# A change to a kernel

A Trainium2 kernel in raw Bass. Each change is traced through the code before it is run; then its result is given, and at the end why.

## The inputs

From the reference program:

~~~python
D_MODEL = 1024
BATCH = 1
SEQ = 2048
DEPTH = 1
DEC_BATCH = 1
DEC_SEQ = 32
PAST_LEN = 1024
CHUNK = 64
MIX_WIDTH = D_MODEL
SB_WIDTH = MIX_WIDTH // 2
SB_HEAD_DIM = 64
SB_HEADS = SB_WIDTH // SB_HEAD_DIM
POOL_WIDTH = MIX_WIDTH - SB_WIDTH
POOL_WINDOWS = (2, 4, 8, 16)
POOL_GROUPS = len(POOL_WINDOWS)
POOL_GC = POOL_WIDTH // POOL_GROUPS
POOL_HIST = max(POOL_WINDOWS) - 1
IN_WIDTH = 3 * SB_WIDTH + POOL_WIDTH
D_FF = -(-8 * D_MODEL // (3 * 256)) * 256
Q_BLOCK = 128
ALPHA = (2 * DEPTH) ** 0.25
BETA = (8 * DEPTH) ** -0.25
LN_EPS = 1e-5
kernel_name = "stickbreak_pool_hybrid_stream_step"
_drawn_inputs = setup_inputs
def setup_inputs(seed: int = 0) -> dict:
    key = jax.random.key(seed)
    ks = jax.random.split(key, 16)
    f32 = jnp.float32
    nrm = lambda k_, s: jax.random.normal(k_, s, f32)
    col_scale = jnp.concatenate([jnp.ones((2 * SB_WIDTH,), f32), jnp.full((SB_WIDTH,), BETA, f32),
                                 jnp.ones((POOL_WIDTH,), f32)])
    return {
        "x_prompt": nrm(ks[0], (BATCH, SEQ, D_MODEL)),
        "x_sample": nrm(ks[1], (DEC_BATCH, DEC_SEQ, D_MODEL)),
        "cache_k": nrm(ks[2], (DEC_BATCH, PAST_LEN, SB_HEADS, SB_HEAD_DIM)),
        "cache_v": nrm(ks[3], (DEC_BATCH, PAST_LEN, SB_HEADS, SB_HEAD_DIM)) * BETA,
        "state_pool": nrm(ks[4], (DEC_BATCH, POOL_HIST, POOL_WIDTH)),
        "w_in": nrm(ks[5], (D_MODEL, IN_WIDTH)) * (D_MODEL ** -0.5) * col_scale[None, :],
        "pool_w": nrm(ks[6], (POOL_GROUPS, POOL_GC, POOL_GC)) * (POOL_GC ** -0.5),
        "pool_scale": 1.0 + 0.02 * nrm(ks[7], (POOL_WIDTH,)),
        "w_out": nrm(ks[8], (MIX_WIDTH, D_MODEL)) * (MIX_WIDTH ** -0.5) * BETA,
        "ln1_g": 1.0 + 0.02 * nrm(ks[9], (D_MODEL,)),
        "ln1_b": 0.02 * nrm(ks[10], (D_MODEL,)),
        "w_gate": nrm(ks[11], (D_MODEL, D_FF)) * (D_MODEL ** -0.5),
        "w_up": nrm(ks[12], (D_MODEL, D_FF)) * (D_MODEL ** -0.5) * BETA,
        "w_down": nrm(ks[13], (D_FF, D_MODEL)) * (D_FF ** -0.5) * BETA,
        "ln2_g": 1.0 + 0.02 * nrm(ks[14], (D_MODEL,)),
        "ln2_b": 0.02 * nrm(ks[15], (D_MODEL,)),
    }
def setup_inputs(seed=0):
    import zlib
    import numpy as np
    out = dict(_drawn_inputs(seed))
    spreads = {}
    factors = {'cache_k': 20.968,
     'pool_scale': 22.05,
     'ln1_g': 2.813,
     'ln1_b': 2.873,
     'ln2_g': 8.238,
     'ln2_b': 8.231,
     'cache_v': 4.312}
    for name, (base, spread) in spreads.items():
        noise = np.random.default_rng([zlib.crc32(name.encode()), seed]).standard_normal(out[name].shape)
        drawn = base * np.exp(spread * noise) if base else spread * noise
        out[name] = __import__('jax').numpy.asarray(drawn.astype(out[name].dtype))
    for name, factor in factors.items():
        out[name] = (out[name] * factor).astype(out[name].dtype)
    return out
~~~

## The kernel

This version passes the check below. Parts that the changes do not touch are left out, as marked.

~~~python
from collections import namedtuple
from contextlib import ExitStack, contextmanager
import concourse.bass as bass
from concourse import mybir
F32 = mybir.dt.float32
F32R = mybir.dt.float32r
ALU = mybir.AluOpType
ACT = mybir.ActivationFunctionType
P = 128
D = 1024
KD = D // P
SEQ = 2048
DEC = 32
TOK = SEQ + DEC
# ... lines 15 to 18 left out
HEADS = 8
# ... lines 20 to 25 left out
ALPHA = 2.0 ** 0.25
# ... lines 27 to 29 left out
TB = 416
NB = TOK // TB
BLOCKS = 4
BT = 4
BW = BT * P
Item = namedtuple("Item", "block head chunk tile width first last sample macro size group")
def list_items():
    items, group = [], 0
# ... lines 38 to 50 left out
SAMPLE_BLOCK = 1
ITEMS = list_items()
N = len(ITEMS)
BASE = [next(n for n in range(N) if ITEMS[n].block == b) for b in range(BLOCKS)] + [N]
def r32(ap):
    return ap.bitcast(F32)
def build(nc, x_prompt, x_sample, cache_k, cache_v, state_pool, w_in, pool_w, pool_scale, w_out,
# ... lines 58 to 63 left out
    sp = state_pool.rearrange("a t c -> (a t) c")
# ... lines 65 to 73 left out
    kT_d = nc.dram_tensor("kT_scratch", [2, SBW, TOK], F32R).ap()
    kcT_d = nc.dram_tensor("kcT_scratch", [2, SBW, PAST], F32R).ap()
    mixT_d = nc.dram_tensor("mixT_scratch", [2, D, TOK], F32R).ap()
    vp_d = nc.dram_tensor("v_scratch", [HEADS, PT, P, 2 * HD], F32R).ap()
    vs_d = nc.dram_tensor("v_sample_scratch", [HEADS, DEC, 2 * HD], F32R).ap()
    vc_d = nc.dram_tensor("v_cache_scratch", [HEADS, CT, P, 2 * HD], F32R).ap()
    top = ExitStack()
    used = []
    def sem(n):
        used.append(nc.alloc_semaphore(name=n))
        return used[-1]
# ... lines 85 to 96 left out
    def sb(ctx, n, shape, dt=F32):
        return ctx.enter_context(nc.sbuf_tensor(n, shape, dt))
    with top:
        passed = nc.alloc_semaphore(name="passed")
        bank = [top.enter_context(nc.psum_tensor(f"bank{i}", [P, 512], F32)) for i in range(8)]
# ... lines 102 to 139 left out
def transpose_inputs(nc, sem, sb, passed, bank, ident, xp, xs, ck, cv, xT, kcT_d, vc_d):
    NX, NK = 4, 2
# ... lines 142 to 148 left out
        k_loaded = [sem(f"kc_loaded{u}") for u in range(NK)]
        v_loaded = [sem(f"vc_loaded{u}") for u in range(NK)]
        v_hi, v_lo = sem("vc_hi"), sem("vc_lo")
        stored = [sem(f"kc_stored{u}") for u in range(NK)]
        turned, hi_done, lo_done = sem("x_turned"), sem("x_hi"), sem("x_lo")
# ... lines 154 to 165 left out
                def load_x(t, u, times, rows):
                    sp.wait_ge(turned, t - NX + 1 + PRIME)
                    sp.sem_inc(passed, 1)
                    if rows == P:
                        sp.dma_start(xin[u][:], xp[bass.ds(t * P, P), :]).then_inc(x_loaded[u], 16)
                    else:
                        sp.dma_start(xin[u][0:DEC, :], xs).then_inc(x_loaded[u], 16)
# ... lines 173 to 184 left out
                def turn_x(t, u, times, rows):
                    pe.wait_ge(x_loaded[u], 16 * times + 16)
                    pe.wait_ge(lo_done, t - 1 + PRIME)
                    for k in range(KD):
                        m = pe.transpose(bank[2 * (u % 2) + k // 4][:, (k % 4) * P:(k % 4) * P + rows],
                                         xin[u][0:rows, k * P:(k + 1) * P], ident[0:rows, 0:rows])
                    m.then_inc(turned, 1)
# ... lines 192 to 260 left out
def project(nc, ctx, sem, sb, passed, bank, ident, xT, w_in, sp_in, pool_w, pool_scale,
# ... lines 262 to 276 left out
    pw = [sb(ctx, f"pw_{n}", [P, 4, P], F32R) for n in ("hi", "lo")]
# ... lines 278 to 292 left out
        sem(n) for n in ("d_done", "d_hi", "d_lo", "pooled_done", "pooled_out", "pooled_hi", "pooled_lo"))
# ... lines 294 to 307 left out
        lo, hi = b * TB, (b + 1) * TB
# ... lines 309 to 311 left out
    with nc.Block() as block:
# ... lines 313 to 380 left out
            def columns(n, u, scale):
                for b in range(NB):
                    act.wait_ge(mm_done, NB * n + b + 1 + PRIME)
                    act.activation(col[u][:, b * TB:(b + 1) * TB], bank[(NB * u + b) % 2][:, 0:TB],
                                   ACT.Copy, scale=scale).then_inc(col_done, 1)
# ... lines 386 to 539 left out
        def _(dve):
# ... lines 541 to 595 left out
            for j in range(U + 1):
# ... lines 597 to 604 left out
                if j < U:
# ... lines 606 to 610 left out
                    src = here
                    for lv in range(c + 1):
# ... lines 613 to 615 left out
                        src = dst
# ... lines 617 to 632 left out
                    dve.tensor_copy(tails[0:DEC, 1, :], bank[6][0:DEC, P:2 * P]).then_inc(hist_done, 1)
def stream(nc, ctx, sem, sb, passed, bank, ident, ident_r, mask_r, maskd_r, eps_t, qT_d, kT_d, kcT_d, vp_d, vs_d, vc_d,
# ... lines 635 to 641 stand in the diff
    PAIRS = FC // 2
# ... lines 643 to 648 stand in the diff
    lnv, rstd = sb(ctx, "lnv", [P, BT + 1]), sb(ctx, "rstd", [P, BT + 1])
    zero_t, zero_r = sb(ctx, "zero_t", [P, 1]), sb(ctx, "zero_r", [P, P], F32R)
    def twice(n, dims):
        lo = sb(ctx, n, [P, *dims], F32R)
        size = 4
        for x in dims:
            size *= x
# ... lines 656 to 661 stand in the diff
    room_end = nc.sbuf_base
    at = [0]
    def piece(n, dims, dt=F32R, rows=P):
        size = 4
        for x in dims:
            size *= x
        size = -(-size // 32) * 32
        at[0] += size
        assert at[0] <= ROOM
        return nc.alloc_sbuf_tensor_at(n, [rows, *dims], dt, offset=room_end - ROOM + at[0] - size)
    def again(n, dims, dt, rows=P):
        size = 4
        for d in dims:
# ... lines 675 to 681 stand in the diff
    aT = [[piece(f"aT{u}{j}", (BW,)) for j in range(2)] for u in range(2)]
    o_hi, o_lo = piece("o_hi", (BW,), F32R, HD), piece("o_lo", (BW,), F32R, HD)
    o_t = again("o_t", (BW,), F32, HD)
    at[0] = 0
    mixT = [piece(f"mixT{j}", (KD, XW)) for j in range(2)]
    wo = []
# ... lines 688 to 694 stand in the diff
        sem(f"a_{n}") for n in ("z", "beta", "rest", "left", "carry", "a", "turn", "aT_hi", "aT_lo", "av"))
    o_moved, o_sum, o_hi_done, o_lo_done, o_stored = (
        sem(f"o_{n}") for n in ("moved", "sum", "hi", "lo", "stored"))
    mixT_loaded, x_loaded, par_loaded = sem("mixT_loaded"), sem("x_loaded"), sem("par_loaded")
    wo_loaded = [sem(f"wo_loaded{u}") for u in range(2)]
    wo_hi, wo_lo, m_sums, m_added = (sem(n) for n in ("wo_hi", "wo_lo", "m_sums", "m_added"))
    bn, var, lnd, rs, centred, normed, shifted = (
        sem(f"n_{n}") for n in ("bn", "var", "ln", "rs", "centred", "normed", "shifted"))
    x_turned, x_hi, x_lo = (sem(f"x_{n}") for n in ("turned", "hi", "lo"))
# ... lines 704 to 706 left out
    gate_up, sig, silu, prod, h_hi, h_lo, down, summed = (
        sem(f"f_{n}") for n in ("gate_up", "sig", "silu", "prod", "h_hi", "h_lo", "down", "sum"))
    y_stored, filled = sem("y_stored"), sem("filled")
    GU_BANK, D_BANK, Z_BANK, T_BANK, O_BANK = 0, 2, 4, 6, 7
    z_ring = {b: [4, 5, 0, 1] if b == 0 else [4, 5] for b in range(BLOCKS)}
    t_ring = {b: [6, 2, 3] if b == 0 else [6] for b in range(BLOCKS)}
    z_at, z_prev, t_at, t_prev = [], [], [], []
    z_user, t_user = {}, {}
    for n, it in enumerate(ITEMS):
# ... lines 716 to 722 left out
    k_loads, v_loads, q_loads = [], [], []
    k_of, v_of, q_of = {}, {}, {}
    sample_items = [n for n in range(N) if ITEMS[n].sample]
    def add_load(loads, ring, n, head, last_user, issues):
        j = len(loads)
        old = loads[j - ring] if j >= ring else None
        part = head % 4 if ITEMS[n].sample else 3
        parts = 3 * sample_items.index(n) + part + 1 if part < 3 else None
        loads.append(Load(j % ring, old and old.item, old and old.parts, issues,
                          (old.done if old else 0) + 16 * issues, last_user, head, parts))
        return j
    for n, it in enumerate(ITEMS):
# ... lines 735 to 741 stand in the diff
    macro_of_k = {j: n for n, js in k_of.items() for j in js}
    macro_of_v = {j: n for n, js in v_of.items() for j in js}
    macro_of_q = {j: next(n for n in range(N) if ITEMS[n].group == g) for g, j in q_of.items()}
    group_last = {it.group: n for n, it in enumerate(ITEMS)}
    o_issues = [0]
    for g in sorted(group_last):
        o_issues.append(o_issues[-1] + 2)
    def columns(u):
        it = ITEMS[u]
        if it.sample:
            return slice(0, it.width)
        return slice((u - it.macro) * P if it.first else 0, BW)
    def opens_group(u):
        it = ITEMS[u]
        return it.first and u == it.macro
    def closes_group(u):
# ... lines 758 to 764 stand in the diff
        return acc_s[:, :] if t == BT else acc[b % 2][:, t, :]
    def rows_of(t):
        return SAMPLE_ROWS if t == BT else slice(0, P)
    def cols_of(t):
        return SAMPLE_COLS if t == BT else slice(t * P, t * P + P)
    LEAD, PIECES = 10, 10
    MIX_SUM, MIX_ADD = LEAD + 2, LEAD + 3
    def mix_count(b):
        return 4 * sum(tiles_of(a) for a in range(b))
# ... lines 774 to 777 left out
    M_STEPS = [norm_step(b) + tiles_of(b) + 1 for b in range(BLOCKS)]
    LN = [(1, 0), (1, 1), (2, 0), (1, 2), (2, 1), (1, 3), (2, 2), (2, 3)]
    ln_tiles = [sum(tiles_of(b) for _, b in LN[:i]) for i in range(len(LN) + 1)]
# ... lines 781 to 798 stand in the diff
        return bank[(GU_BANK if n == 0 else Z_BANK) + g]
    d_before = [2 * PAIRS * sum(tiles_of(a) for a in range(b)) for b in range(BLOCKS + 1)]
    def downs_done(b, p):
        return d_before[b] + 2 * tiles_of(b) * (p + 1)
    with nc.Block() as block:
        @block.sync
        def _(sp):
            def load_k(j):
                ld = k_loads[j]
                it, slot = ITEMS[macro_of_k[j]], k_st[ld.slot]
                if ld.parts_before is not None:
                    sp.wait_ge(z_parts, ld.parts_before)
                elif ld.freed_by is not None:
                    sp.wait_ge(z_done, ld.freed_by + 1)
                rows = slice(ld.head * HD, ld.head * HD + HD)
                for half in range(2):
                    s = slice(half * HD, half * HD + HD)
                    if not it.sample:
                        src = kT_d[:, rows, it.chunk * BW:(it.chunk + 1) * BW]
                    elif it.chunk < 2:
                        src = kcT_d[:, rows, it.chunk * BW:(it.chunk + 1) * BW]
                    else:
                        src = kT_d[:, rows, SEQ:TOK]
# ... lines 822 to 824 left out
            def load_v(j):
                ld = v_loads[j]
# ... lines 827 to 833 left out
                else:
                    src = vc_d if it.sample else vp_d
                    sp.dma_start(r32(slot[:]), r32(src[ld.head, BT * it.chunk:BT * it.chunk + BT, :, :]
                                                .rearrange("t p x -> p t x"))).then_inc(v_loaded[ld.slot], 16)
            def load_q(j):
                ld = q_loads[j]
# ... lines 840 to 844 left out
                for half in range(2):
                    s = slice(half * HD, half * HD + HD)
                    if not it.sample:
                        sp.dma_start(r32(slot[s, :]), r32(qT_d[half, ld.head * HD:ld.head * HD + HD,
                                                               it.block * BW:(it.block + 1) * BW]))\
                          .then_inc(q_loaded[ld.slot], 16)
                    else:
                        for h in range(4):
                            at0 = h * P + h * DEC
                            row = (ld.head + h) * HD
                            sp.dma_start(r32(slot[s, at0:at0 + DEC]), r32(qT_d[half, row:row + HD, SEQ:TOK]))\
                              .then_inc(q_loaded[ld.slot], 16)
            def store_o(g):
                it = ITEMS[group_last[g]]
                sp.wait_ge(o_lo_done, g + 1)
                for j, part in enumerate((o_hi, o_lo)):
                    if it.sample:
                        dst = mixT_d[j, it.head * HD:(it.head + 4) * HD, SEQ:TOK].rearrange("(h d) t -> d h t", h=4)
                        src = part[:, 0:4 * DEC].rearrange("d (h t) -> d h t", h=4)
                    else:
# ... lines 865 to 888 stand in the diff
                if i:
                    sp.wait_ge(shifted, ln_tiles[i])
                for dst, src in zip((gain, bias), (ln1_g, ln1_b) if which == 1 else (ln2_g, ln2_b)):
                    sp.dma_start(dst[:], src.rearrange("(a n) -> a n", a=1).broadcast_to([P, D])).then_inc(par_loaded, 16)
            def load_piece(b, x):
                if x in (0, 5):
                    load_wo(b, x // 5)
                else:
# ... lines 897 to 905 stand in the diff
                for t in range(BT):
                    sp.dma_start(tile(b, t), xp[b * BW + t * P:b * BW + (t + 1) * P, :]).then_inc(x_loaded, 16)
                if tiles_of(b) > BT:
                    sp.wait_ge(filled, 3)
                    sp.dma_start(acc_s[SAMPLE_ROWS, :], xs).then_inc(x_loaded, 16)
# ... lines 911 to 917 stand in the diff
                if m == 0:
                    groups = max(it.group for it in ITEMS if it.block == b) + 1
                    sp.wait_ge(o_stored, 16 * o_issues[groups])
                    load_parameters(1, b)
                if m < LEAD:
                    for x in range(m * PIECES // LEAD, (m + 1) * PIECES // LEAD):
                        load_piece(b, x)
# ... lines 925 to 933 stand in the diff
                    (attention, mixing)[kind](b, s)
            def load_gate(L):
                P0, e, g = L // 4, L // 2 % 2, L % 2
                f = 2 * (P0 % PAIRS) + e
                if P0:
                    sp.wait_ge(gate_up, L - 3)
                sp.dma_start(gw[L % 4][2][:], (w_gate, w_up)[g].rearrange("(k p) f -> p k f", p=P)
                             [:, :, f * P:(f + 1) * P]).then_inc(g_loaded[L % 4], 16)
            def load_down(b, p):
                if p:
# ... lines 944 to 949 stand in the diff
            def store_y(b, t):
# ... lines 951 to 963 stand in the diff
                    pair = PAIRS * b + p
                    more = pair + 1 < PAIRS * BLOCKS
# ... lines 966 to 998 left out
            sp.wait_ge(y_stored, 16 * (BT * BLOCKS + 1))
            sp.wait_ge(o_stored, 16 * o_issues[-1])
        @block.tensor
        def _(pe):
            def scores(n, heads):
# ... lines 1004 to 1007 left out
                if 0 in heads:
                    if n == it.macro and it.first:
# ... lines 1010 to 1016 stand in the diff
                    if n == it.macro:
                        pe.wait_ge(k_loaded[slot], keys[h].done)
                    who = h if it.sample else it.tile
# ... lines 1020 to 1026 left out
                    m.then_inc(z_parts if h < len(keys) - 1 else z_done, 1)
            def turn(u):
                it = ITEMS[u]
                pe.wait_ge(a_done, it.macro + it.size)
# ... lines 1031 to 1042 left out
            def values(u):
                it, cols = ITEMS[u], columns(u)
# ... lines 1045 to 1051 left out
                if it.sample:
                    if opens_group(u):
                        pe.matmul(out[:, 0:P], ident_r[:], zero_r[:], start=True, stop=True)
                    for h, ld in enumerate(held):
                        pe.wait_ge(v_loaded[ld.slot], ld.done)
# ... lines 1057 to 1064 left out
                else:
                    for j in range(2):
# ... lines 1067 to 1074 stand in the diff
                if n + 1 < hi and ITEMS[n + 1].sample:
                    scores(n + 1, range(2))
                if lo <= lo + s - AT_TURN < hi:
                    turn(lo + s - AT_TURN)
                if lo <= lo + s - AT_V < hi:
                    values(lo + s - AT_V)
            def mixing(b, m):
                j, nt = m - MIX_SUM, tiles_of(b)
# ... lines 1083 to 1088 stand in the diff
                    pe.wait_ge(wo_lo, 4 * b + c + 1)
                if mix_count(b) + j >= 2:
# ... lines 1091 to 1097 stand in the diff
                for kind, b, s in due.get(slot, ()):
                    (attention, mixing)[kind](b, s)
            def turn_x(b, t):
                done = BT * b + t
                pe.wait_ge(shifted, ln_tiles[ln_index(1, b)] + t + 1)
                pe.wait_ge(prod, 2 * PAIRS * b)
                pe.wait_ge(x_lo, done)
                for k in range(KD):
                    m = pe.transpose(bank[GU_BANK + k // 4][:, (k % 4) * P:(k % 4 + 1) * P],
                                     tile(b, t)[:, k * P:(k + 1) * P], ident[:, :])
                m.then_inc(x_turned, 1)
            def gate(b, p, e, g, i):
                pair = PAIRS * b + p
                L = 4 * pair + 2 * e + g
# ... lines 1112 to 1121 left out
                for n, k in work[2 * len(parts) * i:2 * len(parts) * (i + 1)]:
                    first, w = parts[n]
# ... lines 1124 to 1128 left out
            def downs(b, p, d):
# ... lines 1130 to 1137 left out
                for e in range(2):
                    for s, (a, w) in enumerate(((0, 0), (0, 1), (1, 0))):
                        m = pe.matmul(bank[D_BANK + index % 2][:], hT[e][a][:, cols_of(t)],
                                      dw[e][w][:, half * 512:half * 512 + 512],
# ... lines 1142 to 1153 stand in the diff
                    for i in range(4):
                        gate(b, p, 0, 0, i)
                        background(next(slot))
# ... lines 1157 to 1164 left out
                for d in range(2 * tiles_of(b)):
                    if b < BLOCKS - 1:
                        background(next(slot))
                        if d % 2 == 0:
                            turn_x(b + 1, d // 2)
                    downs(b, PAIRS - 1, d)
                    if d == 2 * BT - 2 and b < BLOCKS - 1 and tiles_of(b + 1) > BT:
# ... lines 1172 to 1179 stand in the diff
                    z = bank[z_at[n]][:, 0:it.width]
                    act.wait_ge(z_done, n + 1)
                    if n >= RB:
                        old = ITEMS[n - RB]
# ... lines 1184 to 1200 stand in the diff
                act.preload_act_table_set("natural_log_exp_and_others")
                act.wait_ge(normed, ln_tiles[i] + (tiles.start if i == len(LN) - 1 else 0))
# ... lines 1203 to 1206 left out
            def norm(i, t, op):
# ... lines 1208 to 1210 left out
                act.activation(x, x, ACT.Copy, scale=rstd[:, t:t + 1]).then_inc(normed, 1)
            def mixing(b, m):
                nt = tiles_of(b)
# ... lines 1214 to 1220 stand in the diff
                t = m - norm_step(b)
                if 0 <= t < nt:
                    norm(i, t, i)
# ... lines 1224 to 1226 left out
            def gate_hi(L):
                act.wait_ge(g_loaded[L % 4], 16 * (L // 4 + 1))
                act.activation(gw[L % 4][0][:], gw[L % 4][2][:], ACT.Copy).then_inc(g_hi, 1)
            def down_hi(pair, e):
                act.wait_ge(d_loaded[e], 16 * (pair + 1))
                act.activation(dw[e][0][:], dw[e][2][:], ACT.Copy).then_inc(d_hi, 1)
# ... lines 1233 to 1242 left out
            def hidden_hi(b, p, e):
# ... lines 1244 to 1246 left out
                act.activation(hT[e][0][:, 0:w], hT[e][2][:, 0:w], ACT.Copy).then_inc(h_hi, 1)
            def turned_hi(b, t):
                done = BT * b + t
                act.wait_ge(x_turned, done + 1)
                cols = cols_of(t) if t < BT else slice(BW, XW)
                for q in range(2):
# ... lines 1253 to 1266 stand in the diff
                    pair = PAIRS * b + p
                    more = pair + 1 < PAIRS * BLOCKS
# ... lines 1269 to 1314 left out
            last = ln_index(2, BLOCKS - 1)
            for t in range(BT + 1):
                deviation(last, slice(t, t + 1), last + t)
# ... lines 1318 to 1335 stand in the diff
                    dve.wait_ge(rest_done, n + 1)
                    dve.wait_ge(carry_done, n + 1)
                    if n >= RL:
                        dve.wait_ge(a_done, n - RL + 1)
# ... lines 1340 to 1355 stand in the diff
                b, x = LN[i][1], ln_tiles[i] + t
                for half in range(2):
# ... lines 1358 to 1362 left out
            def centre(i, t):
# ... lines 1364 to 1367 left out
                dve.scalar_tensor_tensor(x, x, mv[:, t, 0:1], gain[:], ALU.subtract, ALU.mult).then_inc(centred, 1)
            def mixing(b, m):
                nt = tiles_of(b)
# ... lines 1371 to 1378 stand in the diff
                    if j == 0:
# ... lines 1380 to 1386 stand in the diff
                if 0 <= t < nt:
                    dve.wait_ge(m_added, mix_count(b) + 3 * nt + t + 1)
                    statistics(i, t)
                t = m - stats_step(b) - 1
                if 0 <= t < nt:
                    centre(i, t)
# ... lines 1393 to 1395 left out
            def gate_lo(L):
                dve.wait_ge(g_hi, L + 1)
                dve.tensor_tensor(gw[L % 4][1][:], gw[L % 4][2][:], r32(gw[L % 4][0][:]), ALU.subtract)\
                   .then_inc(g_lo, 1)
# ... lines 1400 to 1434 left out
            def turned_lo(b, t):
                done = BT * b + t
                dve.wait_ge(x_hi, done + 1)
                cols = cols_of(t) if t < BT else slice(BW, XW)
                for q in range(2):
                    src = bank[GU_BANK + q][:, :].rearrange("p (k n) -> p k n", k=4)
                    to = (slice(None), slice(4 * q, 4 * q + 4), cols)
                    m = dve.tensor_tensor(x1T[1][to], src[:, :, rows_of(t)], r32(x1T[0][to]), ALU.subtract)
                m.then_inc(x_lo, 1)
            dve.memset(zero_t[:], 0.0).then_inc(filled, 1)
# ... lines 1445 to 1458 stand in the diff
                    pair = PAIRS * b + p
                    more = pair + 1 < PAIRS * BLOCKS
# ... lines 1461 to 1517 left out
            for t in range(BT + 1):
                for half in range(2):
                    add_down(b, PAIRS - 1, 2 * t + half)
                dve.wait_ge(summed, downs_done(b, PAIRS - 2) + 2 * t + 2)
                statistics(last, t)
# ... lines 1523 to 1530 stand in the diff
                    if n >= RL:
# ... lines 1532 to 1538 stand in the diff
                        pool.tensor_copy(out[:, it.width:it.width + 1], left[prev_chunk(n) % RL][:, 0:1])\
                            .then_inc(carry_done, 1)
                n = lo + s - AT_A
                if lo <= n < hi:
                    w, x = ITEMS[n].width, beta[n % RB]
                    pool.wait_ge(left_done, n + 1)
                    pool.wait_ge(carry_done, n + 1)
                    pool.tensor_tensor(x[:, 0:w], x[:, 0:w], left[n % RL][:, 1:w + 1], ALU.mult).then_inc(a_done, 1)
            def affine(i, t):
# ... lines 1548 to 1551 left out
                pool.tensor_tensor(x, x, bias[:], ALU.add).then_inc(shifted, 1)
            def mixing(b, m):
# ... lines 1554 to 1576 stand in the diff
                    for i in range(4):
                        background(next(slot))
# ... lines 1579 to 1599 left out
def kernel(**inputs):
# ... lines 1601 to 1606 left out
    for name in _INS:
        a = _np.ascontiguousarray(inputs[name])
        arrays[f"in_{name}_dram"] = a
        args.append(nc.dram_tensor(f"in_{name}_dram", a.shape, _mybir.dt.from_np(a.dtype), kind="ExternalInput").ap())
    for i, shape in enumerate(_OUTS):
        args.append(nc.dram_tensor(f"out_{i}_dram", shape, _mybir.dt.float32, kind="ExternalOutput").ap())
# ... lines 1613 to 1615 left out
~~~

## The check

Each version is built for the chip and then run in the instruction-level simulator with its race detector on. The run must end, and the outputs must be finite and agree with the reference within bounds. A version can fail by a data race, a semaphore race, a deadlock, NaN or inf, wrong values, a read of memory that it has not written, or a refusal by the build. The simulator fills memory that was never written with NaN and refuses most reads of bytes that still belong to an earlier tile.

## Change 1, to the kernel above

~~~diff
--- before.py
+++ after.py
@@ -635,7 +635,7 @@
            mixT_d, xp, xs, w_out, ln1_g, ln1_b, w_gate, w_up, w_down, ln2_g, ln2_b, yp, ys):
     XW = BW + DEC
     SAMPLE_ROWS, SAMPLE_COLS = slice(P - DEC, P), slice(XW - P, XW)
-    RB, RL, RK = 11, 5, 3
+    RB, RL, RK, RV = 9, 5, 4, 3
     AT_BETA, AT_LEFT, AT_A, AT_TURN, AT_HI, AT_V = 1, 1, 2, 6, 7, 8
     DRAIN = AT_V + 4
     QW = 256
@@ -643,6 +643,7 @@
     ROOM = 67744
     x1T = [sb(ctx, f"x1T{j}", [P, KD, XW], F32R) for j in range(2)]
     acc = [sb(ctx, f"acc{u}", [P, BT, D]) for u in range(2)]
+    acc1_from = nc.sbuf_base - 4 * BT * D
     acc_s = sb(ctx, "acc_s", [P, D])
     gain, bias = sb(ctx, "gain", [P, D]), sb(ctx, "bias", [P, D])
     stats, mv = sb(ctx, "stats", [P, BT + 1, 2, 6]), sb(ctx, "mv", [P, BT + 1, 2])
@@ -656,6 +657,7 @@
         assert size % 32 == 0
         return lo, nc.alloc_sbuf_tensor_at(n + "_raw", [P, *dims], F32, offset=nc.sbuf_base - size)
     gw = [[sb(ctx, f"gw_hi{u}", [P, KD, P], F32R), *twice(f"gw_lo{u}", (KD, P))] for u in range(4)]
+    dw_from = nc.sbuf_base
     dw = [[sb(ctx, f"dw_hi{u}", [P, D], F32R), *twice(f"dw_lo{u}", (D,))] for u in range(2)]
     hT = [[sb(ctx, f"hT_hi{u}", [P, XW], F32R), *twice(f"hT_lo{u}", (XW,))] for u in range(2)]
     sb(ctx, "room", [P, ROOM // 4])
@@ -675,7 +677,7 @@
             size *= d
         return nc.alloc_sbuf_tensor_at(n, [rows, *dims], dt, offset=room_end - ROOM + at[0] - size)
     k_st = [piece(f"k_st{u}", (2, BW)) for u in range(RK)]
-    v_st = [piece(f"v_st{u}", (BT, P)) for u in range(RK)]
+    v_st = [piece(f"v_st{u}", (BT, P)) for u in range(RV)]
     q_st = [piece(f"q_st{u}", (BW,)) for u in range(2)]
     beta = [piece(f"beta{u}", (BW,), F32) for u in range(RB)]
     left = [piece(f"left{u}", (BW + 8,), F32) for u in range(RL)]
@@ -688,7 +690,14 @@
     for u in range(2):
         hi, lo = piece(f"wo_hi{u}", (KD, QW)), piece(f"wo_lo{u}", (KD, QW))
         wo.append([hi, lo, again(f"wo_raw{u}", (KD, QW), F32)])
-    k_loaded, v_loaded = ([sem(f"{n}_loaded{u}") for u in range(RK)] for n in ("k", "v"))
+    first_wo = [[nc.alloc_sbuf_tensor_at(f"first_wo{u}{n}", [P, KD, QW], dt, offset=start + at0)
+                 for n, dt, at0 in (("hi", F32R, 0), ("lo", F32R, 4 * KD * QW), ("raw", F32, 4 * KD * QW))]
+                for u, start in enumerate((dw_from, acc1_from))]
+    def mix_bank(b, j):
+        return bank[(D_BANK if b == 0 else Z_BANK) + j % 2]
+    def mix_home(b):
+        return (x1T, first_wo) if b == 0 else (mixT, wo)
+    k_loaded, v_loaded = ([sem(f"{n}_loaded{u}") for u in range(r)] for n, r in (("k", RK), ("v", RV)))
     q_loaded = [sem(f"q_loaded{u}") for u in range(2)]
     q_zeroed, z_parts, av_parts = sem("q_zeroed"), sem("z_parts"), sem("av_parts")
     z_done, beta_done, rest_done, left_done, carry_done, a_done, turn_done, aT_hi, aT_lo, av_done = (
@@ -735,7 +744,7 @@
         if n == it.macro:
             heads = range(it.head, it.head + 4) if it.sample else (it.head,)
             k_of[n] = [add_load(k_loads, RK, n, h, n + it.size - 1, 2) for h in heads]
-            v_of[n] = [add_load(v_loads, RK, n, h, n + it.size - 1, 1) for h in heads]
+            v_of[n] = [add_load(v_loads, RV, n, h, n + it.size - 1, 1) for h in heads]
             if it.first:
                 last = max(m for m in range(N) if ITEMS[m].group == it.group)
                 q_of[it.group] = add_load(q_loads, 2, n, it.head, last, 8 if it.sample else 2)
@@ -758,7 +767,10 @@
         return group_last[ITEMS[u].group] == u
     def prev_chunk(n):
         return n - ITEMS[n].size
-    A_STEPS = [BASE[b + 1] - BASE[b] + DRAIN for b in range(BLOCKS)]
+    SEGMENTS = [(0, BASE[2]), (BASE[2], BASE[3]), (BASE[3], N)]
+    A_STEPS = [hi - lo + DRAIN for lo, hi in SEGMENTS]
+    def segment_of(n):
+        return next(g for g, (lo, hi) in enumerate(SEGMENTS) if lo <= n < hi)
     def tiles_of(b):
         return BT + (b == BLOCKS - 1)
     def tile(b, t):
@@ -781,18 +793,29 @@
     def ln_index(which, b):
         return LN.index((which, b))
     SLOTS = 264
+    ATTENTION, MIX, TURN, SPLIT = range(4)
     due = {}
     def spread(ticks, first, end):
-        for i, tick in enumerate(ticks):
-            due.setdefault(first + i * (end - first) // len(ticks), []).append(tick)
-    def attention_ticks(b):
-        return [(0, b, s) for s in range(A_STEPS[b])]
+        weights = [4 if k == ATTENTION and g == 0 and SAMPLE_AT <= s <= SAMPLE_AT + 6 else 1 for k, g, s in ticks]
+        total, before = sum(weights), 0
+        for tick, w in zip(ticks, weights):
+            due.setdefault(first + before * (end - first) // total, []).append(tick)
+            before += w
+    def attention_ticks(g):
+        return [(ATTENTION, g, s) for s in range(A_STEPS[g])]
     def mix_ticks(b):
-        return [(1, b, s) for s in range(M_STEPS[b])]
-    for b, first, mix, end in ((1, 0, 104, 196), (2, 196, SLOTS + 128, SLOTS + 220),
-                               (3, SLOTS + 220, 2 * SLOTS + 160, 2 * SLOTS + 252)):
-        spread(attention_ticks(b), first, mix)
-        spread(mix_ticks(b), mix, end)
+        return [(MIX, b, s) for s in range(M_STEPS[b])]
+    SAMPLE_AT = BASE[2] - 6
+    ahead = iter(attention_ticks(0))
+    before_slots = [next(ahead) for _ in range(BASE[1] + DRAIN)] + [(SPLIT, 0, L) for L in range(4)]
+    for tick in mix_ticks(0) + [(TURN, 0, t) for t in range(BT)]:
+        before_slots.append(tick)
+        before_slots += [next(ahead) for _ in range(2 if tick[0] == MIX and tick[2] < LEAD else 1)]
+    for ticks, first, end in ((list(ahead), 0, 50), (mix_ticks(1), 50, 150),
+                              (attention_ticks(1), 150, SLOTS + 100), (mix_ticks(2), SLOTS + 100, SLOTS + 192),
+                              (attention_ticks(2), SLOTS + 192, 2 * SLOTS + 160),
+                              (mix_ticks(3), 2 * SLOTS + 160, 2 * SLOTS + 252)):
+        spread(ticks, first, end)
     def chunks(b):
         return [(0, BW)] if b < BLOCKS - 1 else [(0, XW // 2), (XW // 2, XW // 2)]
     def gu_bank(g, n):
@@ -865,24 +888,25 @@
                         dst = mixT_d[j, it.head * HD:(it.head + 1) * HD, it.block * BW:(it.block + 1) * BW]
                         src = part[:, :]
                     sp.dma_start(r32(dst), r32(src)).then_inc(o_stored, 16)
-            def step_of(ld, lag, b):
+            def step_of(ld, lag, g):
                 if ld.freed_by is None:
                     return 0
-                return max(0, ld.freed_by - BASE[b] + lag - (ld.parts_before is not None))
+                return max(0, ld.freed_by - SEGMENTS[g][0] + lag - (ld.parts_before is not None))
             loads_at = {}
             for loads, macros, lag, f in ((q_loads, macro_of_q, 1, load_q), (k_loads, macro_of_k, 1, load_k),
                                           (v_loads, macro_of_v, AT_V + 1, load_v)):
                 for j, ld in enumerate(loads):
-                    b = ITEMS[macros[j]].block
-                    loads_at.setdefault((b, step_of(ld, lag, b)), []).append((f, j))
-            def attention(b, s):
-                if b == 0 and s == A_STEPS[b] // 2:
-                    load_x(b)
-                if s > 0 or b == 0:
-                    for f, j in loads_at.get((b, s), ()):
+                    g = segment_of(macros[j])
+                    loads_at.setdefault((g, step_of(ld, lag, g)), []).append((f, j))
+            def attention(g, s):
+                lo, hi = SEGMENTS[g]
+                if g == 0 and s == 16:
+                    load_x(0)
+                if s > 0 or g == 0:
+                    for f, j in loads_at.get((g, s), ()):
                         f(j)
-                u = BASE[b] + s - AT_V - 3
-                if BASE[b] <= u < BASE[b + 1] and closes_group(u):
+                u = lo + s - AT_V - 3
+                if lo <= u < hi and closes_group(u):
                     store_o(ITEMS[u].group)
             def load_parameters(which, b):
                 i = ln_index(which, b)
@@ -897,9 +921,9 @@
                     j, q = divmod(x - 1 - (x > 5), 4)
                     k = slice(2 * q, 2 * q + 2)
                     src = mixT_d[j].rearrange("(k p) t -> p k t", p=P)
-                    sp.dma_start(r32(mixT[j][:, k, 0:BW]), r32(src[:, k, b * BW:(b + 1) * BW])).then_inc(mixT_loaded, 16)
+                    sp.dma_start(r32(mix_home(b)[0][j][:, k, 0:BW]), r32(src[:, k, b * BW:(b + 1) * BW])).then_inc(mixT_loaded, 16)
                     if tiles_of(b) > BT and q == 3:
-                        sp.dma_start(r32(mixT[j][:, :, BW:XW]), r32(src[:, :, SEQ:TOK])).then_inc(mixT_loaded, 16)
+                        sp.dma_start(r32(mix_home(b)[0][j][:, :, BW:XW]), r32(src[:, :, SEQ:TOK])).then_inc(mixT_loaded, 16)
             def load_x(b):
                 if b >= 2:
                     sp.wait_ge(y_stored, 16 * BT * (b - 1))
@@ -911,7 +935,7 @@
             def load_wo(b, c):
                 if c >= 2:
                     sp.wait_ge(m_sums, mix_count(b) + (c - 1) * tiles_of(b))
-                sp.dma_start(wo[c % 2][2][:], w_out.rearrange("(k p) n -> p k n", p=P)[:, :, c * QW:(c + 1) * QW])\
+                sp.dma_start(mix_home(b)[1][c % 2][2][:], w_out.rearrange("(k p) n -> p k n", p=P)[:, :, c * QW:(c + 1) * QW])\
                   .then_inc(wo_loaded[c % 2], 16)
             def mixing(b, m):
                 nt = tiles_of(b)
@@ -925,9 +949,9 @@
                 for c in (2, 3):
                     if m == MIX_SUM + (c - 1) * nt:
                         load_wo(b, c)
-                if m == MIX_SUM + 4 * nt and b < BLOCKS - 1:
+                if m == MIX_SUM + 4 * nt and 1 <= b < BLOCKS - 1:
                     sp.wait_ge(m_sums, mix_count(b + 1))
-                    for f, j in loads_at.get((b + 1, 0), ()):
+                    for f, j in loads_at.get((b, 0), ()):
                         f(j)
             def background(slot):
                 for kind, b, s in due.get(slot, ()):
@@ -944,6 +968,8 @@
                     sp.wait_ge(down, downs_done(b, p - 1))
                 elif b:
                     sp.wait_ge(down, downs_done(b - 1, PAIRS - 1))
+                else:
+                    sp.wait_ge(m_sums, mix_count(1))
                 for e in range(2):
                     f = 2 * p + e
                     sp.dma_start(dw[e][2][:], w_down[f * P:(f + 1) * P, :]).then_inc(d_loaded[e], 16)
@@ -951,13 +977,12 @@
                 sp.wait_ge(shifted, ln_tiles[ln_index(2, b)] + t + 1)
                 dst = ys if t == BT else yp[b * BW + t * P:b * BW + (t + 1) * P, :]
                 sp.dma_start(dst, tile(b, t)[rows_of(t), :]).then_inc(y_stored, 16)
-            for s in range(A_STEPS[0]):
-                attention(0, s)
-                if s == 4:
+            for kind, b, s in before_slots:
+                if kind < TURN:
+                    (attention, mixing)[kind](b, s)
+                if kind == ATTENTION and s == 4:
                     for L in range(4):
                         load_gate(L)
-            for m in range(M_STEPS[0]):
-                mixing(0, m)
             slot = iter(range(BLOCKS * (SLOTS + 32)))
             for b in range(BLOCKS):
                 for p in range(PAIRS):
@@ -1010,7 +1035,7 @@
                         pe.wait_ge(q_loaded[queries.slot], queries.done)
                     if z_prev[n] is not None:
                         pe.wait_ge(left_done, z_prev[n] + 1)
-                    if n - BASE[it.block] < 4 and it.block:
+                    if it.block >= 2 and n - BASE[it.block] < 4:
                         pe.wait_ge(m_added, mix_count(it.block))
                 for h in heads:
                     slot = keys[h].slot
@@ -1067,8 +1092,8 @@
                         m = pe.matmul(out[:, cols], v_st[held[0].slot][:, u - it.macro, :], aT[u % 2][j][:, cols],
                                       start=opens_group(u) and j == 0, stop=closes_group(u) and j == 1)
                 m.then_inc(av_done, 1)
-            def attention(b, s):
-                lo, hi = BASE[b], BASE[b + 1]
+            def attention(g, s):
+                lo, hi = SEGMENTS[g]
                 n = lo + s
                 if n < hi:
                     scores(n, range(2, 4) if ITEMS[n].sample else range(1))
@@ -1083,6 +1108,7 @@
                 if not 0 <= j < 4 * nt:
                     return
                 c, t = divmod(j, nt)
+                turned, weights = mix_home(b)
                 if j == 0:
                     pe.wait_ge(mixT_loaded, 128 * (b + 1) + 32 * (nt > BT))
                 if t == 0:
@@ -1091,7 +1117,7 @@
                     pe.wait_ge(m_added, mix_count(b) + j - 1)
                 for k in range(KD):
                     for i, (a, w) in enumerate(((0, 0), (0, 1), (1, 0))):
-                        x = pe.matmul(bank[Z_BANK + j % 2][:, 0:QW], mixT[a][:, k, cols_of(t)], wo[c % 2][w][:, k, :],
+                        x = pe.matmul(mix_bank(b, j)[:, 0:QW], turned[a][:, k, cols_of(t)], weights[c % 2][w][:, k, :],
                                       start=k == 0 and i == 0, stop=k == KD - 1 and i == 2)
                 x.then_inc(m_sums, 1)
             def background(slot):
@@ -1142,12 +1168,9 @@
                                       start=e == 0 and s == 0, stop=e == 1 and s == 2)
                 m.then_inc(down, 1)
             pe.wait_ge(filled, 3)
-            for s in range(A_STEPS[0]):
-                attention(0, s)
-            for m in range(M_STEPS[0]):
-                mixing(0, m)
-            for t in range(BT):
-                turn_x(0, t)
+            for kind, b, s in before_slots:
+                if kind != SPLIT:
+                    {ATTENTION: attention, MIX: mixing, TURN: turn_x}[kind](b, s)
             slot = iter(range(BLOCKS * (SLOTS + 32)))
             for b in range(BLOCKS):
                 for p in range(PAIRS):
@@ -1172,8 +1195,15 @@
                         turn_x(b + 1, BT)
         @block.scalar
         def _(act):
-            def attention(b, s):
-                lo, hi = BASE[b], BASE[b + 1]
+            def attention(g, s):
+                lo, hi = SEGMENTS[g]
+                u = lo + s - AT_HI
+                if lo <= u < hi:
+                    cols = columns(u)
+                    act.wait_ge(turn_done, u + 1)
+                    if u >= 2:
+                        act.wait_ge(av_done, u - 1)
+                    act.activation(aT[u % 2][0][:, cols], bank[t_at[u]][:, cols], ACT.Copy).then_inc(aT_hi, 1)
                 n = lo + s - AT_BETA
                 if lo <= n < hi:
                     it = ITEMS[n]
@@ -1184,17 +1214,10 @@
                         act.wait_ge(turn_done, old.macro + old.size)
                     act.activation(beta[n % RB][:, 0:it.width], z, ACT.Sigmoid).then_inc(beta_done, 1)
                     act.activation(z, z, ACT.Sigmoid, scale=-1.0).then_inc(rest_done, 1)
-                u = lo + s - AT_HI
-                if lo <= u < hi:
-                    cols = columns(u)
-                    act.wait_ge(turn_done, u + 1)
-                    if u >= 2:
-                        act.wait_ge(av_done, u - 1)
-                    act.activation(aT[u % 2][0][:, cols], bank[t_at[u]][:, cols], ACT.Copy).then_inc(aT_hi, 1)
                 u = lo + s - AT_V - 2
                 if lo <= u < hi and closes_group(u):
-                    g, w = ITEMS[u].group, P if ITEMS[u].sample else BW
-                    act.wait_ge(o_sum, g + 1)
+                    og, w = ITEMS[u].group, P if ITEMS[u].sample else BW
+                    act.wait_ge(o_sum, og + 1)
                     act.activation(o_hi[:, 0:w], o_t[:, 0:w], ACT.Copy).then_inc(o_hi_done, 1)
             def deviation(i, tiles, op):
                 act.wait_ge(var, ln_tiles[i] + tiles.stop)
@@ -1214,7 +1237,8 @@
                 for c in range(4):
                     if m == (LEAD, LEAD + 1, MIX_SUM + 2 * nt - 1, MIX_SUM + 3 * nt - 1)[c]:
                         act.wait_ge(wo_loaded[c % 2], 16 * (2 * b + c // 2 + 1))
-                        act.activation(wo[c % 2][0][:], wo[c % 2][2][:], ACT.Copy).then_inc(wo_hi, 1)
+                        hi, _, raw = mix_home(b)[1][c % 2]
+                        act.activation(hi[:], raw[:], ACT.Copy).then_inc(wo_hi, 1)
                 i = ln_index(1, b)
                 if m == norm_step(b) - 1:
                     deviation(i, slice(0, nt), i)
@@ -1253,14 +1277,11 @@
                     src = bank[GU_BANK + q][:, :].rearrange("p (k n) -> p k n", k=4)
                     m = act.activation(x1T[0][:, 4 * q:4 * q + 4, cols], src[:, :, rows_of(t)], ACT.Copy)
                 m.then_inc(x_hi, 1)
-            for s in range(A_STEPS[0]):
-                attention(0, s)
-            for L in range(4):
-                gate_hi(L)
-            for m in range(M_STEPS[0]):
-                mixing(0, m)
-            for t in range(BT):
-                turned_hi(0, t)
+            for kind, b, s in before_slots:
+                if kind == SPLIT:
+                    gate_hi(s)
+                else:
+                    {ATTENTION: attention, MIX: mixing, TURN: turned_hi}[kind](b, s)
             slot = iter(range(BLOCKS * (SLOTS + 32)))
             for b in range(BLOCKS):
                 for p in range(PAIRS):
@@ -1318,18 +1339,24 @@
                 norm(last, t, last + t)
         @block.vector
         def _(dve):
-            def attention(b, s):
-                lo, hi = BASE[b], BASE[b + 1]
+            def attention(g, s):
+                lo, hi = SEGMENTS[g]
                 u = lo + s - AT_V - 1
                 if lo <= u < hi and closes_group(u):
-                    g, w = ITEMS[u].group, P if ITEMS[u].sample else BW
+                    og, w = ITEMS[u].group, P if ITEMS[u].sample else BW
                     dve.wait_ge(av_done, u + 1)
-                    if g:
-                        dve.wait_ge(o_stored, 16 * o_issues[g])
+                    if og:
+                        dve.wait_ge(o_stored, 16 * o_issues[og])
                     dve.tensor_copy(o_t[:, 0:w], bank[O_BANK][HD:P, 0:w]).then_inc(o_moved, 1)
-                    dve.wait_ge(o_moved, g + 1)
+                    dve.wait_ge(o_moved, og + 1)
                     dve.tensor_tensor(o_t[:, 0:w], bank[O_BANK][0:HD, 0:w], o_t[:, 0:w], ALU.add)\
                        .then_inc(o_sum, 1)
+                u = lo + s - AT_HI
+                if lo <= u < hi:
+                    cols = columns(u)
+                    dve.wait_ge(aT_hi, u + 1)
+                    dve.tensor_tensor(aT[u % 2][1][:, cols], bank[t_at[u]][:, cols], r32(aT[u % 2][0][:, cols]),
+                                      ALU.subtract).then_inc(aT_lo, 1)
                 n = lo + s - AT_LEFT
                 if lo <= n < hi:
                     w, out = ITEMS[n].width, left[n % RL]
@@ -1340,16 +1367,10 @@
                     dve.tensor_tensor_scan(out[:, 0:w][:, ::-1], bank[z_at[n]][:, 0:w][:, ::-1],
                                            zero_t[:, 0:1].broadcast_to([P, w]), out[:, w:w + 1],
                                            ALU.mult, ALU.max).then_inc(left_done, 1)
-                u = lo + s - AT_HI
-                if lo <= u < hi:
-                    cols = columns(u)
-                    dve.wait_ge(aT_hi, u + 1)
-                    dve.tensor_tensor(aT[u % 2][1][:, cols], bank[t_at[u]][:, cols], r32(aT[u % 2][0][:, cols]),
-                                      ALU.subtract).then_inc(aT_lo, 1)
                 u = lo + s - AT_V - 2
                 if lo <= u < hi and closes_group(u):
-                    g, w = ITEMS[u].group, P if ITEMS[u].sample else BW
-                    dve.wait_ge(o_hi_done, g + 1)
+                    og, w = ITEMS[u].group, P if ITEMS[u].sample else BW
+                    dve.wait_ge(o_hi_done, og + 1)
                     dve.tensor_tensor(o_lo[:, 0:w], o_t[:, 0:w], r32(o_hi[:, 0:w]), ALU.subtract)\
                        .then_inc(o_lo_done, 1)
             def statistics(i, t):
@@ -1371,8 +1392,8 @@
                 for c in range(4):
                     if m == (LEAD, LEAD + 1, MIX_SUM + 2 * nt - 1, MIX_SUM + 3 * nt - 1)[c]:
                         dve.wait_ge(wo_hi, 4 * b + c + 1)
-                        dve.tensor_tensor(wo[c % 2][1][:], wo[c % 2][2][:], r32(wo[c % 2][0][:]), ALU.subtract)\
-                           .then_inc(wo_lo, 1)
+                        hi, lo, raw = mix_home(b)[1][c % 2]
+                        dve.tensor_tensor(lo[:], raw[:], r32(hi[:]), ALU.subtract).then_inc(wo_lo, 1)
                 j = m - MIX_ADD
                 if 0 <= j < 4 * nt:
                     c, t = divmod(j, nt)
@@ -1380,7 +1401,7 @@
                         dve.wait_ge(x_loaded, 16 * (BT * (b + 1) + (nt > BT)))
                     dve.wait_ge(m_sums, mix_count(b) + j + 1)
                     x = tile(b, t)[:, c * QW:(c + 1) * QW]
-                    dve.scalar_tensor_tensor(x, x, ALPHA, bank[Z_BANK + j % 2][:, 0:QW], ALU.mult, ALU.add)\
+                    dve.scalar_tensor_tensor(x, x, ALPHA, mix_bank(b, j)[:, 0:QW], ALU.mult, ALU.add)\
                        .then_inc(m_added, 1)
                 i = ln_index(1, b)
                 t = m - stats_step(b)
@@ -1445,14 +1466,11 @@
             dve.memset(r32(zero_r[:]), 0.0).then_inc(filled, 1)
             dve.memset(acc_s[:], 0.0).then_inc(filled, 1)
             dve.wait_ge(filled, 3)
-            for s in range(A_STEPS[0]):
-                attention(0, s)
-            for L in range(4):
-                gate_lo(L)
-            for m in range(M_STEPS[0]):
-                mixing(0, m)
-            for t in range(BT):
-                turned_lo(0, t)
+            for kind, b, s in before_slots:
+                if kind == SPLIT:
+                    gate_lo(s)
+                else:
+                    {ATTENTION: attention, MIX: mixing, TURN: turned_lo}[kind](b, s)
             slot = iter(range(BLOCKS * (SLOTS + 32)))
             for b in range(BLOCKS):
                 for p in range(PAIRS):
@@ -1523,8 +1541,17 @@
                 centre(last, t)
         @block.gpsimd
         def _(pool):
-            def attention(b, s):
-                lo, hi = BASE[b], BASE[b + 1]
+            def zero_queries(g):
+                ld = q_loads[q_of[g]]
+                if ld.freed_by is not None:
+                    pool.wait_ge(z_done, ld.freed_by + 1)
+                pool.memset(r32(q_st[ld.slot][:]), 0.0).then_inc(q_zeroed, 1)
+            sample_groups = [g for g in sorted(group_last) if ITEMS[group_last[g]].sample]
+            zero_at = {(0, q_loads[q_of[g]].freed_by + 1): g for g in sample_groups}
+            def attention(g, s):
+                if (g, s) in zero_at:
+                    zero_queries(zero_at[g, s])
+                lo, hi = SEGMENTS[g]
                 n = lo + s
                 if n < hi:
                     it, out = ITEMS[n], left[n % RL]
@@ -1532,7 +1559,7 @@
                         pool.wait_ge(a_done, n - RL + 1)
                     if it.first:
                         if n == lo and lo:
-                            pool.wait_ge(m_sums, mix_count(b))
+                            pool.wait_ge(m_sums, mix_count(it.block))
                         pool.memset(out[:, it.width:it.width + 1], 1.0).then_inc(carry_done, 1)
                     else:
                         pool.wait_ge(left_done, prev_chunk(n) + 1)
@@ -1554,23 +1581,12 @@
                 t = m - norm_step(b)
                 if 0 <= t < tiles_of(b):
                     affine(ln_index(1, b), t)
-            def zero_queries(g):
-                ld = q_loads[q_of[g]]
-                if ld.freed_by is not None:
-                    pool.wait_ge(z_done, ld.freed_by + 1)
-                pool.memset(r32(q_st[ld.slot][:]), 0.0).then_inc(q_zeroed, 1)
-            sample_groups = [g for g in sorted(group_last) if ITEMS[group_last[g]].sample]
-            zero_at = {(ITEMS[group_last[g]].block, q_loads[q_of[g]].freed_by - BASE[SAMPLE_BLOCK] + 1): g
-                       for g in sample_groups}
             def background(slot):
                 for kind, b, s in due.get(slot, ()):
-                    if kind == 0 and (b, s) in zero_at:
-                        zero_queries(zero_at[b, s])
                     (attention, mixing)[kind](b, s)
-            for s in range(A_STEPS[0]):
-                attention(0, s)
-            for m in range(M_STEPS[0]):
-                mixing(0, m)
+            for kind, b, s in before_slots:
+                if kind < TURN:
+                    (attention, mixing)[kind](b, s)
             slot = iter(range(BLOCKS * (SLOTS + 32)))
             for b in range(BLOCKS):
                 for p in range(PAIRS):
~~~

### Trace

1. The hunks in order.
 - Rings: `RB` 11 to 9, `RK` 3 to 4, new `RV` = 3. These touch `beta`, `k_st`, `v_st` and `k_loaded`/`v_loaded`.
 - `acc1_from`, `dw_from` and `first_wo` place block 0's w_out tiles over `dw` and `acc[1]`. `mix_home(0)` gives `(x1T, first_wo)`, and `mix_bank(0, j)` gives banks 2 and 3.
 - `SEGMENTS` merges attention blocks 0 and 1. `before_slots` interleaves attention, block 0 mixing, gate splitting and the first turns. `spread` becomes weighted, and slot ranges move.
 - sync: loads are keyed by segment, `load_x(0)` moves to step 16, the prefetch key changes, and `load_down(0,0)` waits on `m_sums`.
 - tensor: the `m_added` guard now covers only blocks 2 and 3.
 - scalar and vector: the `AT_HI` parts move ahead of beta and left.
 - gpsimd: `zero_queries` moves into `attention`.

2. Space in `ROOM`. One more `k_st` is 2·512·4 = 4096 bytes. Two fewer `beta` are 2·2048 = 4096 bytes. `v_st` stays at three. The total is unchanged, so `assert at[0] <= ROOM` holds.

3. Does `first_wo` fit its hosts? One `hi` is 4·8·256 = 8192 bytes; `lo` and `raw` share the next 8192. Each `dw[u]` is 4096 for hi plus 4096 for lo, with raw aliased on lo by `twice`. Two make 16384, starting at `dw_from`, an exact fit. `acc[1]` is 4·4·1024 = 16384, and `acc1_from = nc.sbuf_base - 4 * BT * D` is taken right after it: exact again. Names differ by u and n.

4. When do the hosts come back into use? `dw` is first written by `load_down(0, 0)`, which has the new branch `sp.wait_ge(m_sums, mix_count(1))`, that is 16, all the block 0 sums. `first_wo[0]` is dead by then. `acc[1]` is written by `load_x(1)`, which waits on nothing for b = 1. Its call is in left-out lines after `before_slots`; if it follows the first `load_down` it is covered. The printed lines do not show that order.

5. `x1T` as mixing input. The DMA writes `mix_home(b)[0][j]` through `r32`; shape [P, KD, XW] and type F32R match `mixT`. The first overwrite is `turned_hi(0, t)`, after `x_turned`. PE issues `turn_x` after every block 0 mixing matmul in `before_slots`, and the Trainium skill's TensorE page says matmuls start and complete in program order. The `x_turned` increment therefore follows all reads of `x1T`.

6. Banks 2 and 3 in block 0 mixing, against `t_ring[0] = [6, 2, 3]`. The first BASE[1] + 12 steps run before mixing. Values for u reach BASE[1] + 3, so all block 0 turns are finished on PE. ACT and DVE reads of bank `t_at` come before `aT_lo`, whose consumer is `values`; the wait itself lies in left-out lines, but it already guards the aT read. Block 1 uses z banks 4, 5 and t bank 6, disjoint from 2, 3 and from banks 0, 1 of `turn_x`. `downs` reuses 2, 3 after `turn_x(0, 3)` waited for four shifted tiles, which follow every `m_added`.

7. The dropped guard for block 1. Its old purpose was mixing on banks 4, 5; block 0 mixing no longer goes there. Ordinary reuse waits on `left_done, z_prev[n] + 1`, with `z_user` created once for all items. Block 2 still waits `m_added >= mix_count(2)`. The guard is complete.

8. Ring `RB` = 9. ACT does beta n at step n+1 and waits for the turns of item n-9's macro. With a macro of four the last such item is at most n-6, turned at PE step n. Step n comes before n+1, so there is no cycle. PE at step n uses `aT_lo` of n-8, made at step n-1. Moving `AT_HI` first only needs turns and values from PE step s-1; DVE's aT_lo needs ACT's first instruction of the same step. This closes.

9. `RK` = 4 for sample items. Each sample macro takes four k loads, so head h reuses head h of the previous macro. Parts 0 to 2 wait `z_parts`, with 3·index + part + 1, and are issued at step `freed_by`; head 3 waits `z_done` one step later. PE scores heads 0, 1 of n+1 in step n and heads 2, 3 at n+1. At the first sample item, heads 0 to 3 replace the last four prompt loads; only head 3 can become free at that same step, where it is needed. No cycle.

10. Does `next(ahead)` run out? With four-tile blocks and the sample items, BASE[1] is about 32 and BASE[2] about 102, so segment 0 has about 114 steps. 44 go first. Mixing adds 20 for the lead, one for each later tick, and 4 for turns. M_STEPS would have to exceed 56 to exhaust it; LEAD + 3 + 16 plus normalisation gives about 40. About 16 steps are left for slots 0 to 50.

11. Interleaving order. Sync's `mixing(0, 0)` waits `o_stored` for block 0; its last `store_o` is at step BASE[1] + 10, within the first BASE[1] + 12 steps. `load_wo(0, 2)` at m = 16 waits `m_sums` 4, produced through m = 15. PE's `m_added` wait is for a DVE tick already behind it. SPLIT is taken only by ACT and DVE and needs only the gate DMAs, issued at step 4. Sync and gpsimd skip TURN, where they have no part.

12. `ROOM` reuse in block 1. `mixing(1, 0)` waits `o_stored` for every block 1 group, the sample included, so all of segment 0 is over before `mixT` or `wo` is written. Prefetch for segment 1 is `loads_at.get((b, 0))` with b = 1, after `m_sums >= mix_count(2)`; segment 2 follows with b = 2. Gpsimd's first carry waits `m_sums, mix_count(it.block)`, with block 2 at `BASE[2]`. The renumbering is consistent.

13. Query zeroing. The key `(0, freed_by + 1)` is also `load_q`'s step. Gpsimd waits for `z_done` from PE step `freed_by`, already behind it. The two sample groups have different `freed_by` items. This closes.

14. Moved slots. Mixing 1 now runs over 50 to 150, so its first add needs `x_loaded` around slot 80; mixing 2 starts at SLOTS + 100, and its parameters wait on LN (2, 0). The pair loop that places `load_x(1)` and LN (2, 0) is left out. If either came later than those slots, the in-order queues could lock. The printed lines show neither.

15. Weighing. Space, bank use, rings and segment keys all close. The riskiest access is the raw w_out load into `acc[1]` and `dw`; for `dw` the line that closes it is `sp.wait_ge(m_sums, mix_count(1))`. For `acc[1]` and the earlier mixing slots the deciding calls are unseen: a race there ranks first, a deadlock second, neither established. The forecast is a pass.

Verdict before the run: it passes the check (chance of passing: 73 in 100).

### Result

The version passed the check. It also gave the right result on a Trainium2 chip.

## Why change 1 passed

A near version deadlocked:

~~~text
DeadlockException: Deadlock detected!
simulate(): machine quiescent with 15 timeline(s) still parked — deadlock:
  The program has branches, so an instruction said to be still to come may never run.
  Core 0: SP is stuck at I-4059 (DMACopy, kernel.py:878): q_zeroed (Sem153) is 1 and must be >= 2. Everything found on this core that adds to it has run; PL I-28772 (Memset, kernel.py:1579) is the last in program order.
  Core 0: DVE is stuck at I-24048 (TensorTensor, kernel.py:1429): f_sig (Sem201) is 0 and must be >= 1. ACT I-20420 (Activation, kernel.py:1265) would add 1, but ACT is stuck at it; 87 more instructions would add to it.
[cut]
~~~

From that version to this one:

~~~diff
--- before.py
+++ after.py
@@ -1542,5 +1542,14 @@
         @block.gpsimd
         def _(pool):
+            def zero_queries(g):
+                ld = q_loads[q_of[g]]
+                if ld.freed_by is not None:
+                    pool.wait_ge(z_done, ld.freed_by + 1)
+                pool.memset(r32(q_st[ld.slot][:]), 0.0).then_inc(q_zeroed, 1)
+            sample_groups = [g for g in sorted(group_last) if ITEMS[group_last[g]].sample]
+            zero_at = {(0, q_loads[q_of[g]].freed_by + 1): g for g in sample_groups}
             def attention(g, s):
+                if (g, s) in zero_at:
+                    zero_queries(zero_at[g, s])
                 lo, hi = SEGMENTS[g]
                 n = lo + s
@@ -1573,15 +1582,6 @@
                 if 0 <= t < tiles_of(b):
                     affine(ln_index(1, b), t)
-            def zero_queries(g):
-                ld = q_loads[q_of[g]]
-                if ld.freed_by is not None:
-                    pool.wait_ge(z_done, ld.freed_by + 1)
-                pool.memset(r32(q_st[ld.slot][:]), 0.0).then_inc(q_zeroed, 1)
-            sample_groups = [g for g in sorted(group_last) if ITEMS[group_last[g]].sample]
-            zero_at = {(0, q_loads[q_of[g]].freed_by + 1): g for g in sample_groups}
             def background(slot):
                 for kind, b, s in due.get(slot, ()):
-                    if kind == ATTENTION and (b, s) in zero_at:
-                        zero_queries(zero_at[b, s])
                     (attention, mixing)[kind](b, s)
             for kind, b, s in before_slots:
~~~

The easiest place to break is the zeroing of the sample query slots. Sample queries are loaded only into parts of `slot`, so Pool must zero it first and raise `q_zeroed`. Merging blocks 0 and 1 puts part of segment 0 in `before_slots` and the rest in `due`, so the keys `(0, q_loads[q_of[g]].freed_by + 1)` may fall in either.

The line that holds is inside Pool's `attention`: `if (g, s) in zero_at: zero_queries(zero_at[g, s])`. Both the `before_slots` loop and `background` call `attention`, so each key is met once. SP's segment 0 query loads use the same step, and Pool's `z_done` wait is for earlier PE work.

The near version tested `zero_at` only in `background`. The message has SP stuck at a DMACopy with `q_zeroed` 1 where 2 is needed, and Memset I-28772 the last in program order. One memset was never issued, likely the first sample group's, whose step fell in `before_slots`; the second's ran. DVE's wait on `f_sig` is likely downstream. The rule, from code and message: an increment must be issued on every path that runs its tick.

The trace in hindsight. Step 13 decided it only in part: it matched the key and the `z_done` order, but never asked which caller runs that step.

Step 10 is likely false in "about 40" and "About 16 steps are left", which rest on left-out lines. With BASE[2] = 102 and the sample items last, the keys are steps 88 and 96. One skipped memset means `before_slots` stops between them. It takes 58 + M_STEPS steps, so M_STEPS is 31 to 38 and 18 to 25 steps remain.

The placement of `load_x(1)` (step 4) and the LN timing (step 14) were left open; the pass settles them for this run.

To carry over. When a schedule is split between a prologue list and a background loop, check that every side action keyed to a tick is issued by each caller that runs its tick, and count the semaphore increments that its waiters need.
